# A change to a kernel

A Trainium2 kernel in Tile for eight cores. Each change is traced through the code before it is run; then its result is given, and at the end why.

## The inputs

From the reference program:

~~~python
D_MODEL = 1024
BATCH = 1
SEQ = 512
DEPTH = 1
CONV_DIM = 512
CONV_WIDTH = 3
N_HEADS = 16
N_KV_HEADS = 4
HEAD_DIM = 64
GROUP = N_HEADS // N_KV_HEADS
CMP_LEN = 32
CMP_STRIDE = 16
CMP_HIDDEN = 256
SEL_LEN = 64
SEL_TOP = 16
WINDOW = 512
Q_BLOCK = 64
N_NSA_BRANCHES = 3
D_FF = -(-8 * D_MODEL // (3 * 256)) * 256
EPS = 1e-6
Q_COLS = N_HEADS * HEAD_DIM
KV_COLS = N_KV_HEADS * HEAD_DIM
IN_SIZES = (CONV_DIM, CONV_DIM, CONV_DIM, Q_COLS,
            KV_COLS, KV_COLS, KV_COLS, KV_COLS, KV_COLS, KV_COLS,
            N_NSA_BRANCHES * N_HEADS, D_MODEL, D_MODEL)
IN_COLS = sum(IN_SIZES)
kernel_name = "hybrid_shortconv_nsa_gated_merge"
_drawn_inputs = setup_float32
def setup_float32(seed: int = 0) -> dict:
    key = jax.random.key(0)
    ks = jax.random.split(key, 20)
    L = DEPTH
    nrm = lambda k, shape, fan_in: jax.random.normal(k, shape, jnp.float32) * (fan_in ** -0.5)
    gain = lambda k, shape: 1.0 + 0.05 * jax.random.normal(k, shape, jnp.float32)
    return {
        "x": jax.random.normal(ks[0], (BATCH, SEQ, D_MODEL), jnp.float32),
        "w_in": nrm(ks[1], (L, D_MODEL, IN_COLS), D_MODEL),
        "conv_w": nrm(ks[2], (L, CONV_WIDTH, CONV_DIM), CONV_WIDTH),
        "w_conv_out": nrm(ks[3], (L, CONV_DIM, D_MODEL), CONV_DIM),
        "cmp_pos_k": 0.1 * jax.random.normal(ks[4], (L, CMP_LEN, HEAD_DIM), jnp.float32),
        "cmp_w1_k": nrm(ks[5], (L, CMP_LEN * HEAD_DIM, CMP_HIDDEN), CMP_LEN * HEAD_DIM),
        "cmp_w2_k": nrm(ks[6], (L, CMP_HIDDEN, HEAD_DIM), CMP_HIDDEN),
        "cmp_pos_v": 0.1 * jax.random.normal(ks[7], (L, CMP_LEN, HEAD_DIM), jnp.float32),
        "cmp_w1_v": nrm(ks[8], (L, CMP_LEN * HEAD_DIM, CMP_HIDDEN), CMP_LEN * HEAD_DIM),
        "cmp_w2_v": nrm(ks[9], (L, CMP_HIDDEN, HEAD_DIM), CMP_HIDDEN),
        "w_attn_out": nrm(ks[10], (L, Q_COLS, D_MODEL), Q_COLS),
        "w_o": nrm(ks[11], (L, D_MODEL, D_MODEL), D_MODEL),
        "g_mix": gain(ks[12], (L, D_MODEL)),
        "g_ffn": gain(ks[13], (L, D_MODEL)),
        "w_gate": nrm(ks[14], (L, D_MODEL, D_FF), D_MODEL),
        "w_up": nrm(ks[15], (L, D_MODEL, D_FF), D_MODEL),
        "w_down": nrm(ks[16], (L, D_FF, D_MODEL), D_FF),
        "g_final": gain(ks[17], (D_MODEL,)),
    }
def setup_float32(seed=0):
    import zlib
    import numpy as np
    out = dict(_drawn_inputs(seed))
    spreads = {}
    factors = {'cmp_pos_k': 32.685, 'cmp_pos_v': 3.527}
    for name, (base, spread) in spreads.items():
        noise = np.random.default_rng([zlib.crc32(name.encode()), seed]).standard_normal(out[name].shape)
        drawn = base * np.exp(spread * noise) if base else spread * noise
        out[name] = __import__('jax').numpy.asarray(drawn.astype(out[name].dtype))
    for name, factor in factors.items():
        out[name] = (out[name] * factor).astype(out[name].dtype)
    return out
def setup_inputs():
    return {k: jnp.asarray(v).astype(jnp.bfloat16) for k, v in setup_float32(0).items()}
~~~

## The kernel

This version passes the check below. Parts that the changes do not touch are left out, as marked.

~~~python
from concourse import mybir
import concourse.bass as bass
from concourse.libnrt import PhysicalAddress, get_dma_mask_from_physical, logical_to_physical_core_id
from concourse.masks import make_identity, make_causal_mask
ACT = mybir.ActivationFunctionType
ALU = mybir.AluOpType
AX = mybir.AxisListType
BF = mybir.dt.bfloat16
F32 = mybir.dt.float32
I32 = mybir.dt.int32
ALL8 = ("core_a", "core_b", "hbm")
G8 = [list(range(8))]
EPS = 1e-6
NEG = -1.0e30
def input_shard_spec():
    return {
        "w_gate": (None, None, ALL8),
        "w_up": (None, None, ALL8),
        "w_down": (None, ALL8, None),
    }
def kernel(tc, ins, outs):
    nc = tc.nc
# ... lines 23 to 25 left out
    PE, DVE, SC, GP, SP = nc.tensor, nc.vector, nc.scalar, nc.gpsimd, nc.sync
    pid = nc.partition_id()
    kvh = pid // 2
    with tc.sbuf_pool(name="cst", bufs=1) as C, tc.sbuf_pool(name="wk", bufs=2) as W, \
            tc.sbuf_pool(name="tiny", bufs=4) as T, \
            tc.psum_pool(name="p2", bufs=2) as P, tc.psum_pool(name="p1", bufs=1) as P1:
        def bank(tag, shape=(128, 512), dt=F32):
            return (P if tag in ("pp", "s", "st") else P1).tile(list(shape), dt, name="b_" + tag, tag=tag)
        gm = C.tile([8, 128], BF, name="gm")
        gf = C.tile([8, 128], BF, name="gf")
        pos = C.tile([32, 128], BF, name="pos")
        xtt = C.tile([128, 4, 1024], BF, name="xtt", tag="xt")
        xt = [xtt[:, t, :] for t in range(4)]
        SP.dma_start(out=gm[:], in_=ins["g_mix"][0, :].rearrange("(k p) -> k p", p=128))
        for t in range(4):
            SP.dma_start(out=xt[t], in_=x[0, 128 * t:128 * (t + 1), :])
        def wload(dst, start, n):
            SP.dma_start(out=dst, in_=win[0, :, bass.ds(start, n)].rearrange("(k p) f -> p k f", p=128))
        wq = C.tile([128, 8, 128], BF, name="wq", tag="x_a")
        wkk = C.tile([128, 8, 128], BF, name="wkk", tag="x_b")
        wvg = C.tile([128, 8, 134], BF, name="wvg")
        wg48 = C.tile([128, 8, 48], BF, name="wg48")
        wcv = C.tile([128, 8, 128], BF, name="wcv", tag="x_c")
        wcb = C.tile([128, 8, 128], BF, name="wcb", tag="x_d")
        wh = C.tile([128, 8, 64], BF, name="wh")
        wgc = C.tile([128, 8, 128], BF, name="wgc", tag="x_e")
        wga = C.tile([128, 8, 128], BF, name="wga", tag="x_f")
        w1 = [C.tile([128, 16, 256], BF, name=f"w1{n}", tag=f"w1{n}") for n in "kv"]
        w2 = [C.tile([128, 2, 64], BF, name=f"w2{n}") for n in "kv"]
# ... lines 55 to 62 left out
        SP.dma_start(out=gf[:], in_=ins["g_ffn"][0, :].rearrange("(k p) -> k p", p=128))
        SP.dma_start(out=pos[0:16, :], in_=ins["cmp_pos_k"][0].rearrange("(j p) d -> j (p d)", p=2))
        SP.dma_start(out=pos[16:32, :], in_=ins["cmp_pos_v"][0].rearrange("(j p) d -> j (p d)", p=2))
# ... lines 66 to 71 left out
        cw = C.tile([64, 3], BF, name="cw")
# ... lines 73 to 76 left out
        wco = C.tile([64, 8, 1024], BF, name="wco")
        SP.dma_start(out=wco[:], in_=ins["w_conv_out"][0].rearrange("(r p) f -> p r f", p=64))
        xo = C.tile([128, 512], BF, name="xo")
        xr = x[0].rearrange("(t s a) f -> t s a f", s=8, a=16)
        for hf in range(2):
# ... lines 82 to 84 left out
        wao = C.tile([128, 8, 1024], BF, name="wao")
        wo = C.tile([128, 8, 1024], BF, name="wo")
        for hf in range(2):
            SP.dma_start(out=wao[:, 4 * hf:4 * hf + 4, :], in_=ins["w_attn_out"][0, 512 * hf:512 * hf + 512, :].rearrange("(r p) f -> p r f", p=128))
        for hf in range(2):
            SP.dma_start(out=wo[:, 4 * hf:4 * hf + 4, :], in_=ins["w_o"][0, 512 * hf:512 * hf + 512, :].rearrange("(r p) f -> p r f", p=128))
        wg = C.tile([128, 8, 352], BF, name="wg")
        wu = C.tile([128, 8, 352], BF, name="wu")
        wd = C.tile([128, 3, 1024], BF, name="wd")
        gfin = C.tile([128, 256], BF, name="gfin")
        idn = C.tile([128, 128], BF, name="idn")
        make_identity(nc, idn[:])
        warm = C.tile([128, 1], F32, name="warm")
        epst = C.tile([128, 1], F32, name="epst")
        DVE.memset(epst[:], EPS)
        SC.activation(warm[:], epst[:], ACT.Sqrt)
        onesf = C.tile([128, 128], F32, name="onesf")
        DVE.memset(onesf[:], 1.0 / 1024)
        one1 = C.tile([1, 1], F32, name="one1")
        DVE.memset(one1[:], 1.0)
        cm = C.tile([128, 128], BF, name="cm")
        make_causal_mask(nc, cm[:], mask_val=NEG)
        cmT = C.tile([128, 128], BF, name="cmT")
        GP.memset(cmT[:], 0.0)
        GP.affine_select(out=cmT[:], in_=cmT[:], compare_op=ALU.is_ge, fill=NEG, base=0, pattern=[[1, 128]], channel_multiplier=-1)
        kaug = [C.tile([128, 512], BF, name=f"kaug{b}") for b in range(2)]
        qaug = [C.tile([128, 512], BF, name=f"qaug{h}") for h in range(2)]
# ... lines 112 to 116 left out
        vaug = C.tile([128, 2, 4, 65], BF, name="vaug")
        GP.memset(vaug[:], 1.0)
        mc = C.tile([128, 4, 32], F32, name="mc")
        GP.memset(mc[:], 0.0)
        GP.affine_select(out=mc[:], in_=mc[:], compare_op=ALU.is_ge, fill=NEG, base=-31, pattern=[[128, 4], [-16, 32]], channel_multiplier=1)
        vcb = C.tile([64, 128], BF, name="vcb")
        GP.memset(vcb[:], 0.0)
        upad = C.tile([64, 514], BF, name="upad")
        GP.memset(upad[:, 0:2], 0.0)
        quad = C.tile([128, 4, 32], F32, name="quad")
        pairf = C.tile([128, 64], F32, name="pairf")
        def periodic(ap, period, value):
            GP.memset(ap, 0.0)
            for o in range(0, 128, period):
                GP.affine_select(out=ap, in_=ap, compare_op=ALU.not_equal, fill=value, base=-o,
                                 pattern=[[0, n] for n in ap.shape[1:-1]] + [[-1, period]], channel_multiplier=1)
        gmT = C.tile([128, 8], F32, name="gmT")
        gfT = C.tile([128, 8], F32, name="gfT")
        posT = C.tile([128, 32], BF, name="posT")
        nT = C.tile([128, 8, 512], BF, name="nT", tag="big0")
        oT = C.tile([128, 8, 64], BF, name="oT")
        bcv = C.tile([64, 8, 64], BF, name="bcv")
        Gc = C.tile([128, 8, 64], BF, name="Gc")
        Ga = C.tile([128, 8, 64], BF, name="Ga")
        oA = C.tile([128, 8, 64], BF, name="oA")
        bA = C.tile([64, 8, 64], BF, name="bA")
        GcA = C.tile([128, 8, 64], BF, name="GcA")
        GaA = C.tile([128, 8, 64], BF, name="GaA")
        perm = lambda ap: ap.rearrange("p (t s a) -> p t s a", t=4, s=8)
        own = lambda ap: ap.rearrange("p s (t a) -> p t s a", t=4)
        with tc.manual_schedule(engines={mybir.EngineType.PE, mybir.EngineType.DVE, mybir.EngineType.Activation}):
            dum = bank("o")
            def spin(n):
                for _ in range(n):
                    PE.matmul(dum[:, 0:128], lhsT=idn[:], rhs=idn[:], start=True, stop=True)
            spin(8)
            ss = C.tile([128, 4], F32, name="ss")
            pg = bank("m", (128, 64), BF)
            PE.transpose(pg[:, 0:8], gm[:], idn[0:8, 0:8])
            DVE.tensor_copy(gmT[:], pg[:, 0:8])
            for t in range(4):
                jk = W.tile([128, 1024], BF, name="jk", bufs=1)
                SC.activation(jk[:], xt[t], ACT.Square, accum_out=ss[:, t:t + 1])
                pt = bank("pp" if t % 2 else "s", (128, 8, 128), BF)
                for k in range(8):
                    PE.transpose(pt[:, k, :], xt[t][:, 128 * k:128 * k + 128], idn[:])
                if t == 3:
                    rv = C.tile([128, 4], F32, name="rv")
# ... lines 165 to 170 left out
            rh = C.tile([128, 4], F32, name="rh")
# ... lines 172 to 174 left out
            dg = C.tile([128, 4, 128], F32, name="dg", tag="f0")
            for t in range(4):
                DVE.tensor_scalar(dg[:, t], idn[:], rv[:, t:t + 1], 1024.0, op0=ALU.mult, op1=ALU.mult)
            def proj(w, m):
                ps = bank("pp")
                for k in range(8):
                    PE.matmul(ps[0:m, :], lhsT=w[:, k, :], rhs=nT[:, k, :], start=(k == 0), stop=(k == 7))
                return ps
            def mul(out, a, b):
                DVE.tensor_tensor(out, a, b, op=ALU.mult)
            R = C.tile([128, 512], F32, name="R")
# ... lines 186 to 202 left out
            msum = C.tile([128, 2, 32], BF, name="msum")
# ... lines 204 to 208 left out
            R2 = C.tile([64, 512], F32, name="R2")
            GP.tensor_tensor(R2[:], R[0:64, :], R[0:64, :], op=ALU.mult)
            blk = [C.tile([128, 16, 32], BF, name=f"blk{n}") for n in "kv"]
            gat = C.tile([128, 4, 6], F32, name="gat")
            negm = [C.tile([128, 4, 2], BF, name=f"negm{h}") for h in range(2)]
            osum = C.tile([128, 4, 128], F32, name="osum")
            osb = C.tile([128, 4, 128], BF, name="osb")
            obc = C.tile([128, 4, 2, 64], F32, name="obc")
            kcm = C.tile([64, 32], BF, name="kcm")
            ge = C.tile([128, 4, 32], BF, name="ge")
            z = C.tile([128, 4, 32], F32, name="z")
            pce = C.tile([128, 4, 2, 32], BF, name="pce")
            ic = C.tile([128, 4, 2], F32, name="ic")
            def stage_cv():
                ps = bank("pp")
                for k in range(8):
                    PE.matmul(ps[:], lhsT=wcv[:, k, :], rhs=nT[:, k, :], start=(k == 0), stop=(k == 7))
                    yield
                cvt = C.tile([128, 512], BF, name="cvt")
                mul(cvt[:], ps[:], R[:])
                for i in range(2):
                    src = cvt[64 * i:64 * i + 64, :]
                    for p in range(2):
                        for jj in range(2):
                            ap = src[:, 16 * jj:16 * jj + 496].rearrange("d (n j p) -> d j n p", j=8, p=2)[:, :, :, p]
                            (SC.copy if jj and i == 0 else GP.tensor_copy)(blk[i][64 * p:64 * p + 64, 8 * jj:8 * jj + 8, 0:31], ap)
            def stage_v():
                for t2 in range(2):
                    pv = bank("mo"[t2], (128, 2, 134))
                    for t in range(2):
                        for k in range(8):
                            tt = 2 * t2 + t
                            PE.matmul(pv[:, t, :], lhsT=nT[:, k, 128 * tt:128 * tt + 128], rhs=wvg[:, k, :], start=(k == 0), stop=(k == 7))
                            if k % 4 == 3:
                                yield
                    for t in range(2):
                        tt = 2 * t2 + t
                        SC.activation(vaug[:, :, tt, 0:64], pv[:, t, 0:128].rearrange("p (b d) -> p b d", b=2), ACT.Copy, scale=rv[:, tt:tt + 1])
                        SC.activation(gat[:, tt, :], pv[:, t, 128:134], ACT.Tanh, scale=rh[:, tt:tt + 1])
                DVE.tensor_scalar(gat[:], gat[:], 0.5, 0.5, op0=ALU.mult, op1=ALU.add)
            hs = C.tile([64, 512], BF, name="hs")
            bs = C.tile([64, 512], BF, name="bs")
            u0 = C.tile([64, 512], F32, name="u0")
            def stage_h():
                ph = bank("pp")
                for k in range(8):
                    PE.matmul(ph[0:64, :], lhsT=wh[:, k, :], rhs=nT[:, k, :], start=(k == 0), stop=(k == 7))
                    yield
                SC.copy(hs[:], ph[0:64, :])
            def stage_conv():
                pc = bank("pp")
                for k in range(8):
                    PE.matmul(pc[:], lhsT=wcb[:, k, :], rhs=nT[:, k, :], start=(k == 0), stop=(k == 7))
                    yield
                cwf = C.tile([64, 3], F32, name="cwf")
                GP.tensor_copy(cwf[:], cw[:])
                mul(u0[:], pc[0:64, :], hs[:])
                yield
                mul(bs[:], pc[64:128, :], R[64:128, :])
                GP.tensor_tensor(upad[:, 2:514], u0[:], R2[:], op=ALU.mult)
                yield
                yield
                yield
                cv = C.tile([64, 512], F32, name="cv")
                DVE.tensor_scalar(cv[:], upad[:, 0:512], cwf[:, 0:1], None, op0=ALU.mult)
                yield
                DVE.scalar_tensor_tensor(u0[:], in0=upad[:, 1:513], scalar=cwf[:, 1:2], in1=cv[:], op0=ALU.mult, op1=ALU.add)
                yield
                DVE.scalar_tensor_tensor(cv[:], in0=upad[:, 2:514], scalar=cwf[:, 2:3], in1=u0[:], op0=ALU.mult, op1=ALU.add)
                GP.tensor_tensor(own(bcv[:]), perm(cv[:]), perm(bs[:]), op=ALU.mult)
            def stage_gate(w, dst, eng):
                ps = bank("pp")
                for k in range(8):
                    PE.matmul(ps[:], lhsT=w[:, k, :], rhs=nT[:, k, :], start=(k == 0), stop=(k == 7))
                    yield
                tg = W.tile([128, 512], F32, name="tg")
                mul(tg[:], ps[:], R[:])
                SC.activation(tg[:], tg[:], ACT.Tanh, scale=0.5)
                eng.tensor_scalar(own(dst[:]), perm(tg[:]), 0.5, 0.5, op0=ALU.mult, op1=ALU.add)
            def stage_pos():
                pg2 = bank("m", (128, 64), BF)
                PE.transpose(pg2[:, 0:8], gf[:], idn[0:8, 0:8])
                PE.transpose(pg2[:, 32:64], pos[:], idn[0:32, 0:32])
                DVE.tensor_copy(gfT[:], pg2[:, 0:8])
                DVE.tensor_copy(posT[:], pg2[:, 32:64])
                for i in range(2):
                    GP.tensor_copy(blk[i][:, :, 31:32], posT[:, 16 * i:16 * i + 16].unsqueeze(2))
                yield
            def stage_hid(i):
                pc = bank("mo"[i], (128, 2, 32))
                for hc in range(2):
                    for j in range(16):
                        PE.matmul(pc[:, hc, :], lhsT=w1[i][:, j, 128 * hc:128 * hc + 128], rhs=blk[i][:, j, :], start=(j == 0), stop=(j == 15))
                        if j % 8 == 7:
                            yield
                pcb = T.tile([128, 2], F32, name="pcb")
                DVE.tensor_copy(pcb[:], pc[:, :, 31])
                DVE.tensor_tensor(z[:, 2 * i:2 * i + 2, :], pc[:], pcb[:].unsqueeze(2).to_broadcast([128, 2, 32]), op=ALU.add)
            def stage_gelu():
                z2 = C.tile([128, 4, 32], F32, name="z2")
                mul(z2[:], z[:], z[:])
                DVE.tensor_scalar(z2[:], z2[:], 0.044715, 1.0, op0=ALU.mult, op1=ALU.add)
                mul(z2[:], z2[:], z[:])
                th = C.tile([128, 4, 32], F32, name="th")
                SC.activation(th[:], z2[:], ACT.Tanh, scale=0.7978845608028654)
                DVE.scalar_tensor_tensor(ge[:], in0=th[:], scalar=1.0, in1=z[:], op0=ALU.add, op1=ALU.mult)
                ge2 = C.tile([128, 2, 2, 32], BF, name="ge2")
                for d in range(2):
                    GP.tensor_copy(ge2[:, :, d, :], ge[:, 2:4, :])
                yield
                yield
                yield
                pk = bank("m", (64, 128))
                for hc in range(2):
                    PE.matmul(pk[:, 0:32], lhsT=w2[0][:, hc, :], rhs=ge[:, hc, :], start=(hc == 0), stop=(hc == 1))
                for hc in range(2):
                    PE.matmul(pk[:, 64:128], lhsT=ge2[:, hc, :, :].rearrange("p a b -> p (a b)"), rhs=w2[1][:, hc, :], start=(hc == 0), stop=(hc == 1))
                DVE.tensor_scalar(kcm[:], pk[:, 0:32], 0.5, None, op0=ALU.mult)
                SC.activation(vcb[0:32, 0:64], pk[0:32, 64:128], ACT.Copy, scale=0.5)
                SC.activation(vcb[32:64, 64:128], pk[32:64, 64:128], ACT.Copy, scale=0.5)
            def stage_cscore():
                sc = bank("o", (128, 4, 2, 32))
                for t in range(4):
                    for h in range(2):
                        PE.matmul(sc[:, t, h, :], lhsT=qaug[h][0:64, 128 * t:128 * t + 128], rhs=kcm[:], start=True, stop=True)
                sm = C.tile([128, 4, 2, 32], F32, name="sm")
                DVE.tensor_tensor(sm[:], sc[:], mc[:].unsqueeze(2).to_broadcast([128, 4, 2, 32]), op=ALU.add)
                mx = C.tile([128, 4, 2], F32, name="mxc")
                DVE.tensor_reduce(mx[:], sm[:], axis=AX.X, op=ALU.max)
                DVE.tensor_scalar(mx[:], mx[:], -1.0e20, None, op0=ALU.max)
                DVE.tensor_tensor(sm[:], sm[:], mx[:].unsqueeze(3).to_broadcast([128, 4, 2, 32]), op=ALU.subtract)
                SC.activation(pce[:], sm[:], ACT.Exp, scale=0.125)
                dc = C.tile([128, 4, 2], F32, name="dc")
                DVE.tensor_reduce(dc[:], pce[:], axis=AX.X, op=ALU.add)
                DVE.tensor_scalar(ic[:], dc[:], 1e-30, None, op0=ALU.max)
                DVE.reciprocal(ic[:], ic[:])
                mul(ic[:], ic[:], gat[:, :, 0:2])
                yield
            def stage_cout():
                pct = bank("m", (64, 512), BF)
                for t in range(4):
                    PE.transpose(pct[:, 128 * t:128 * t + 128], pce[:, t].rearrange("p h n -> p (h n)"), idn[:])
                pcs = C.tile([64, 512], BF, name="pcs")
                SC.copy(pcs[:], pct[:])
                yield
                yield
                yield
                oc = bank("o", (128, 4, 2, 64))
                for t in range(4):
                    PE.matmul(oc[:, t].rearrange("p h d -> p (h d)"), lhsT=pcs[:, 128 * t:128 * t + 128], rhs=vcb[:], start=True, stop=True)
                mul(obc[:], oc[:], ic[:].unsqueeze(3).to_broadcast([128, 4, 2, 64]))
                yield
            def both(a, b):
                a, b = iter(a), iter(b)
                live = [a, b]
                while live:
                    for g in list(live):
                        try:
                            next(g)
                        except StopIteration:
                            live.remove(g)
                            continue
                        yield
            def chain(*gs):
                for g in gs:
                    yield from g
            work = chain(stage_cv(), stage_v(), stage_pos(), stage_h(), stage_hid(0), stage_hid(1),
                         both(stage_conv(), chain(stage_gelu(), stage_cscore())),
                         both(stage_gate(wgc, Gc, GP), stage_cout()))
            def fill(n):
                for _ in range(n):
                    next(work, None)
            def row_max(h, nf, hook=None):
                mt = T.tile([128, 4, 2], F32, name="mt")
                for t in range(4):
                    n = 128 * (t + 1)
                    nb = 2 if t < 2 else 1
                    for b0 in range(0, 2, nb):
                        s = bank("s", (128, nb, 512 // nb))
                        for bi in range(nb):
                            PE.matmul(s[:, bi, 0:n], lhsT=qaug[h][:, n - 128:n], rhs=kaug[b0 + bi][:, 0:n], start=True, stop=False)
                            PE.matmul(s[:, bi, n - 128:n], lhsT=idn[:], rhs=cm[:], start=False, stop=True)
                        DVE.tensor_reduce(mt[:, t, b0:b0 + nb], s[:, :, 0:n], axis=AX.X, op=ALU.max)
                        fill(nf)
                    if t == 1 and hook:
                        hook()
                DVE.tensor_scalar(negm[h][:], mt[:], -1.0, None, op0=ALU.mult)
            def put_max(h):
                nm = bank("o", (66, 512), BF)
                for t in range(4):
                    PE.transpose(nm[64:66, 128 * t:128 * t + 128], negm[h][:, t, :], idn[:])
                SC.copy(qaug[h][64:66, :], nm[64:66, :])
            def scores(h, b, fills):
                pts = []
                for j in range(4):
                    st = bank("st")
                    n = 512 - 128 * j
                    PE.matmul(st[:, 0:n], lhsT=kaug[b][:, 128 * j:128 * j + 128], rhs=qaug[h][:, 128 * j:512], start=True, stop=False)
                    PE.matmul(st[:, 0:128], lhsT=idn[:], rhs=cmT[:], start=False, stop=True)
                    pt = W.tile([128, 512], BF, name=f"pt{j}")
                    SC.activation(pt[:, 0:n], st[:, 0:n], ACT.Exp, scale=0.125)
                    pts.append(pt)
                    fill(fills[j])
                return pts
            def weigh(h, b, pts):
                o = bank("s", (128, 4, 65))
                for t in range(4):
                    for j in range(t + 1):
                        PE.matmul(o[:, t, :], lhsT=pts[j][:, 128 * (t - j):128 * (t - j) + 128], rhs=vaug[:, b, j, :], start=(j == 0), stop=(j == t))
                ir = T.tile([128, 4], F32, name="ir")
                DVE.tensor_scalar(ir[:], o[:, :, 64], 1e-30, None, op0=ALU.max)
                DVE.reciprocal(ir[:], ir[:])
                mul(ir[:], ir[:], gat[:, :, 2 * (b + 1) + h])
                irb = ir[:].unsqueeze(2).to_broadcast([128, 4, 64])
                hsl = slice(64 * h, 64 * h + 64)
                if b == 0:
                    mul(osum[:, :, hsl], o[:, :, 0:64], irb)
                else:
                    ob = W.tile([128, 4, 64], F32, name="ob")
                    mul(ob[:], o[:, :, 0:64], irb)
                    DVE.tensor_tensor((osb if h else osum)[:, :, hsl], osum[:, :, hsl], ob[:], op=ALU.add)
            fill(8)
            row_max(0, 1)
            row_max(1, 2, lambda: put_max(0))
            p00 = scores(0, 0, (2, 3, 2, 2))
            put_max(1)
            p01 = scores(0, 1, (1, 3, 2, 2))
            weigh(0, 0, p00)
            p10 = scores(1, 0, (2, 3, 3, 2))
            weigh(0, 1, p01)
            p11 = scores(1, 1, (2, 3, 3, 2))
            weigh(1, 0, p10)
            fill(100)
            GP.tensor_tensor(osum[:, :, 64:128], osum[:, :, 64:128], obc[:, :, 1, :], op=ALU.add)
            GP.tensor_tensor(osb[:, :, 0:64], osum[:, :, 0:64], obc[:, :, 0, :], op=ALU.add)
            weigh(1, 1, p11)
            work = stage_gate(wga, Ga, DVE)
            fill(7)
            pot = bank("m", (128, 512), BF)
            for t in range(4):
                PE.transpose(pot[:, 128 * t:128 * t + 128], osb[:, t, :], idn[:])
            DVE.tensor_copy(own(oT[:]), perm(pot[:]))
            fill(100)
            with tc.collective(replica_groups=G8, shared_outs=[bA[:], GcA[:], oA[:], GaA[:]], sems=4) as cc:
                for i, (d, s) in enumerate(((bA, bcv), (GcA, Gc), (oA, oT), (GaA, Ga))):
                    inc = cc.remote_dma_broadcast_einops(d[:], s[:], remote_sem=cc.sems[i], rearrange="R p S f -> S p R f")
                    cc.wait_inc(cc.sems[i], inc, acquire=[d[:]])
            DVE.tensor_copy(wg[0:1, 0, 0:1], oT[0:1, 0, 0:1])
            SP.dma_start(out=wg[:], in_=ins["w_gate"][0].rearrange("(k p) f -> p k f", p=128))
            SP.dma_start(out=wu[:], in_=ins["w_up"][0].rearrange("(k p) f -> p k f", p=128))
            SP.dma_start(out=wd[:, 0:2, :], in_=ins["w_down"][0, 0:256, :].rearrange("(k p) f -> p k f", p=128))
            SP.dma_start(out=wd[0:96, 2, :], in_=ins["w_down"][0, 256:352, :])
            for fq in range(4):
                SP.dma_start(out=gfin[32 * fq:32 * fq + 32, :], in_=ins["g_final"][256 * fq:256 * fq + 256].partition_broadcast(32))
            xoT = C.tile([128, 2, 4, 64], BF, name="xoT")
            pxo = bank("pp", (128, 4, 2, 64), BF)
            for c in range(4):
                PE.transpose(pxo[:, c].rearrange("p h i -> p (h i)"), xo[:, 128 * c:128 * c + 128], idn[:])
            DVE.tensor_copy(xoT[:].rearrange("p h c i -> p c h i"), pxo[:])
            yc = bank("pp", (128, 8, 64))
            for c in range(8):
                for r in range(8):
                    PE.matmul(yc[:, c, :], lhsT=wco[:, r, 128 * c:128 * c + 128], rhs=bA[:, r, :], start=(r == 0), stop=(r == 7))
            m1 = C.tile([128, 8, 64], F32, name="m1", tag="x_a")
            mul(m1[:], yc[:], GcA[:])
            phT = [bank("st", (128, 4, 64)) for _ in range(2)]
            for hf in range(2):
                PE.matmul(phT[hf][:].rearrange("p c i -> p (c i)"), lhsT=idn[:], rhs=xoT[:, hf].rearrange("p c i -> p (c i)"), start=True, stop=False)
            mix = C.tile([128, 8, 64], BF, name="mix")
            m2 = C.tile([128, 8, 64], F32, name="m2", tag="x_b")
            for ch in range(2):
                ya = bank("s", (128, 4, 64))
                cs = slice(4 * ch, 4 * ch + 4)
                for c in range(4):
                    for r in range(8):
                        col = 128 * (4 * ch + c)
                        PE.matmul(ya[:, c, :], lhsT=wao[:, r, col:col + 128], rhs=oA[:, r, :], start=(r == 0), stop=(r == 7))
                mul(m2[:, cs, :], ya[:], GaA[:, cs, :])
                DVE.tensor_tensor(mix[:, cs, :], m1[:, cs, :], m2[:, cs, :], op=ALU.add)
            for kh, hf in ((0, 0), (0, 1), (1, 0), (1, 1)):
# ... lines 489 to 492 left out
            gh = [C.tile([128, 4, 64], BF, name=f"gh{i}") for i in range(2)]
            N2 = [C.tile([128, 4, 8, 64], BF, name=f"N2{i}", tag="w1" + "kv"[i]) for i in range(2)]
            rr = C.tile([128, 64], F32, name="rr")
            RR = C.tile([128, 8, 64], F32, name="RR", tag="x_c")
# ... lines 497 to 502 left out
            h32 = C.tile([128, 512], F32, name="h32", tag="x_d")
            DVE.tensor_tensor(h32[:], ph[:], xo[:], op=ALU.add)
            jk2 = C.tile([128, 512], BF, name="jk2")
            ssh = C.tile([128, 1], F32, name="ssh")
            SC.activation(jk2[:], h32[:], ACT.Square, accum_out=ssh[:])
            SC.activation(warm[:], ssh[:], ACT.Sqrt)
            dsq = C.tile([128, 64], F32, name="dsq")
            DVE.tensor_scalar(dsq[:], pairf[:], ssh[:], None, op0=ALU.mult)
            hb = C.tile([128, 512], BF, name="hb")
            SC.copy(hb[:], h32[:])
            hlo = C.tile([128, 512], BF, name="hlo")
            GP.tensor_tensor(hlo[:], h32[:], hb[:], op=ALU.subtract)
            act = C.tile([128, 3, 512], BF, name="act")
            Dtt = C.tile([128, 2, 2, 1024], BF, name="Dtt", tag="xt")
            RS = [C.tile([128, 2, 1024], BF, name=f"RS{i}") for i in range(2)]
            FA = C.tile([128, 2, 8, 256], BF, name="FA", tag="big0")
            FO = [C.tile([128, 256], BF, name=f"FO{i}") for i in range(2)]
            gps = [bank("pp"), bank("pp"), bank("s"), bank("s"), bank("st"), bank("st")]
            ms = (128, 128, 96)
            def gate_up(kh, j, g):
                w = wu if g else wg
                for k in range(4):
                    PE.matmul(gps[2 * j + g][0:ms[j], :], lhsT=w[:, 4 * kh + k, 128 * j:128 * j + ms[j]],
                              rhs=N2[kh][:, k].rearrange("p r i -> p (r i)"), start=(kh == 0 and k == 0), stop=(kh == 1 and k == 3))
            with tc.collective(replica_groups=G8, shared_outs=[N2[0][:], N2[1][:], RR[:]], sems=3) as cc:
                for hf in range(2):
                    i0 = cc.remote_dma_broadcast_einops(N2[hf][:], gh[hf][:], remote_sem=cc.sems[hf], repeat="R p c f -> S p c R f")
                    cc.wait_inc(cc.sems[hf], i0, acquire=[N2[hf][:]])
                gate_up(0, 0, 0)
                gate_up(0, 0, 1)
                pss = bank("m", (128, 64))
                PE.matmul(pss[:], lhsT=onesf[:], rhs=dsq[:], start=True, stop=True)
                SC.activation(rr[:], pss[:], ACT.Sqrt, bias=epst[:])
                DVE.reciprocal(rr[:], rr[:])
                SC.activation(warm[:], rr[:, 0:1], ACT.Silu)
                i2 = cc.remote_dma_broadcast_einops(RR[:], rr[:], remote_sem=cc.sems[2], repeat="R p f -> S p R f")
                cc.wait_inc(cc.sems[2], i2, acquire=[RR[:]])
            GP.memset(FA[:], 0.0)
            for j, g in ((1, 0), (1, 1), (2, 0), (2, 1)):
                gate_up(0, j, g)
            pr = lambda ap: ap.rearrange("p (s t a) -> p s t a", s=8, t=4)
            for j in range(3):
                m = ms[j]
                gate_up(1, j, 0)
                sg = W.tile([128, 512], F32, name="sg")
                RRf = RR[0:m].rearrange("p r i -> p (r i)")
                mul(sg[0:m, :], gps[2 * j][0:m, :], RRf)
                SC.activation(sg[0:m, :], sg[0:m, :], ACT.Silu)
                gate_up(1, j, 1)
                if j == 0:
                    rrow = C.tile([1, 512], F32, name="rrow")
                    GP.tensor_copy(rrow[:].rearrange("p (t r a) -> p t r a", t=4, r=8), RR[0:1].rearrange("p r (t a) -> p t r a", t=4))
                    prt = bank("m", (128, 4))
                    for t in range(4):
                        PE.matmul(prt[:, t:t + 1], lhsT=rrow[:, 128 * t:128 * t + 128], rhs=one1[:], start=True, stop=True)
                    rtok = C.tile([128, 4], F32, name="rtok")
                    DVE.tensor_copy(rtok[:], prt[:])
                    psf = [bank("m", (128, 256)), bank("o", (128, 256))]
                    for p in range(2):
                        for i, src in enumerate((hb, hlo)):
                            for fq in range(4):
                                c0 = 64 * (fq // 2) + 32 * p
                                PE.matmul(psf[p][32 * fq:32 * fq + 32, :], lhsT=idn[:, c0:c0 + 32], rhs=src[:, 256 * (fq % 2):256 * (fq % 2) + 256],
                                          start=(i == 0), stop=False)
                mul(act[0:m, j, :].rearrange("p (t s a) -> p s t a", t=4, s=8), pr(sg[0:m, :]), pr(gps[2 * j + 1][0:m, :]))
            tags = ["pp", "pp", "s", "s", "st", "st", "pp", "pp"]
            for p in range(2):
                grp = [(t, hf, bank(tags[4 * p + 2 * t + hf])) for t in range(2) for hf in range(2)]
                for js in ((0, 1), (2,)):
                    for t, hf, pd in grp:
                        for j in js:
                            tt = 2 * p + t
                            PE.matmul(pd[:], lhsT=act[0:ms[j], j, 128 * tt:128 * tt + 128], rhs=wd[0:ms[j], j, 512 * hf:512 * hf + 512], start=(j == 0), stop=(j == 2))
                for t, hf, pd in grp:
                    dst, sc1 = Dtt[:, p, t, 512 * hf:512 * hf + 512], rtok[:, 2 * p + t:2 * p + t + 1]
                    if hf:
                        SC.activation(dst, pd[:], ACT.Copy, scale=sc1)
                    else:
                        DVE.tensor_scalar(dst, pd[:], sc1, None, op0=ALU.mult)
            SC.activation(warm[:], Dtt[:, 1, 1, 1023:1024], ACT.Square)
            SC.activation(warm[:], epst[:], ACT.Sqrt)
            orr = out[0].rearrange("(t r a) f -> t a r f", t=4, r=8)
            def finish(p):
                for t in range(2):
                    for fq in range(4):
                        PE.matmul(psf[p][32 * fq:32 * fq + 32, :], lhsT=msum[:, t, :], rhs=RS[p][:, t, 256 * fq:256 * fq + 256], start=False, stop=(t == 1))
                ssf = T.tile([128, 1], F32, name="ssf")
                SC.activation(jk2[:, 0:256], psf[p][:], ACT.Square, accum_out=ssf[:])
                psr = bank("st", (128, 1))
                PE.matmul(psr[:], lhsT=quad[:].rearrange("p c i -> p (c i)"), rhs=ssf[:], start=True, stop=True)
                rf = T.tile([128, 1], F32, name="rf")
                SC.activation(rf[:], psr[:], ACT.Sqrt, bias=epst[:])
                DVE.reciprocal(rf[:], rf[:])
                DVE.scalar_tensor_tensor(FO[p][:], in0=psf[p][:], scalar=rf[:], in1=gfin[:], op0=ALU.mult, op1=ALU.mult)
            with tc.collective(replica_groups=G8, shared_outs=[RS[0][:], RS[1][:], FA[:]], sems=4) as cc:
                for p in range(2):
                    i0 = cc.remote_dma_broadcast_einops(RS[p][:], Dtt[:, p], remote_sem=cc.sems[p], rearrange="R (S a) t f -> S (R a) t f")
                    cc.wait_inc(cc.sems[p], i0, acquire=[RS[p][:]])
                for p in range(2):
                    finish(p)
                    for arm in tc.SwitchCoreId([mybir.EngineType.Pool]):
                        me = arm.logical % 8
                        phys = [logical_to_physical_core_id(arm.logical - me + r, arm.node_id_4 & 1, trn_type="TRN2") for r in range(8)]
                        masks = [get_dma_mask_from_physical(c, phys[0]) for c in phys]
                        pa = PhysicalAddress.from_phys(phys[0])
                        cc.remote_dma(FA[:, p, me, :], FO[p][:], remote_sem=cc.sems[2 + p], pid=pa.pnc, routing_id=pa.rid, dma_engine_mask=masks[me])
                        if me == 0:
                            cc.wait_inc(cc.sems[2 + p], sum(bin(m).count("1") for m in masks), acquire=[FA[:, p]])
            for p in range(2):
                for t in range(2):
                    for fq in range(4):
                        p0 = 32 * fq + 16 * t
                        eng = SP if fq % 2 else SC
                        eng.dma_start(out=orr[2 * p + t, :, :, 256 * fq:256 * fq + 256], in_=FA[p0:p0 + 16, p, :, :])
~~~

## The check

Each version is built for the chip and then run in the instruction-level simulator with its race detector on. The run must end, and the outputs must be finite and agree with the reference within bounds. A version can fail by a data race, a semaphore race, a deadlock, NaN or inf, wrong values, a read of memory that it has not written, or a refusal by the build. The simulator fills memory that was never written with NaN and refuses most reads of bytes that still belong to an earlier tile. Tile gives a tile its slot at its first write; tiles of one tag take their slots in the order in which the code first writes them, while other ready work may be reordered; a deadlock over slots is found when the kernel is built. The race detector takes semaphore waits and drains, with what follows from them, as order. Queue order serves between TensorE's matmuls and transposes, except in the row-tile case below; on another engine it does not order a compute instruction's write after an earlier compute instruction's read, whatever the distance. It also counts as data races, when nothing orders them, two engines on one PSUM bank and 32-partition quadrant, reads included; two matmuls from different row tiles of one tiling mode into one bank and quadrant; and two Pool instructions in which different Q7 cores both read or both write the same 16 partitions, the cores being counted from each operand's start partition. A wait on an engine's compute instruction covers its earlier compute instructions. Most reads of SBUF or PSUM bytes last written under another tensor's name are refused, padding included.

## Change 1, to the kernel above

~~~diff
--- before.py
+++ after.py
@@ -144,7 +144,7 @@
         GaA = C.tile([128, 8, 64], BF, name="GaA")
         perm = lambda ap: ap.rearrange("p (t s a) -> p t s a", t=4, s=8)
         own = lambda ap: ap.rearrange("p s (t a) -> p t s a", t=4)
-        with tc.manual_schedule(engines={mybir.EngineType.PE, mybir.EngineType.DVE, mybir.EngineType.Activation}):
+        with tc.manual_schedule(engines={mybir.EngineType.PE, mybir.EngineType.DVE, mybir.EngineType.Activation, mybir.EngineType.Pool}):
             dum = bank("o")
             def spin(n):
                 for _ in range(n):
@@ -246,6 +246,8 @@
                         SC.activation(vaug[:, :, tt, 0:64], pv[:, t, 0:128].rearrange("p (b d) -> p b d", b=2), ACT.Copy, scale=rv[:, tt:tt + 1])
                         SC.activation(gat[:, tt, :], pv[:, t, 128:134], ACT.Tanh, scale=rh[:, tt:tt + 1])
                 DVE.tensor_scalar(gat[:], gat[:], 0.5, 0.5, op0=ALU.mult, op1=ALU.add)
+            cwf = C.tile([64, 3], F32, name="cwf")
+            dcw = C.tile([64, 3, 64], BF, name="dcw")
             hs = C.tile([64, 512], BF, name="hs")
             bs = C.tile([64, 512], BF, name="bs")
             u0 = C.tile([64, 512], F32, name="u0")
@@ -255,27 +257,25 @@
                     PE.matmul(ph[0:64, :], lhsT=wh[:, k, :], rhs=nT[:, k, :], start=(k == 0), stop=(k == 7))
                     yield
                 SC.copy(hs[:], ph[0:64, :])
+                GP.tensor_copy(cwf[:], cw[:])
+                for k in range(3):
+                    GP.tensor_scalar(dcw[:, k, :], idn[0:64, 0:64], cwf[:, k:k + 1], None, op0=ALU.mult)
             def stage_conv():
                 pc = bank("pp")
                 for k in range(8):
                     PE.matmul(pc[:], lhsT=wcb[:, k, :], rhs=nT[:, k, :], start=(k == 0), stop=(k == 7))
                     yield
-                cwf = C.tile([64, 3], F32, name="cwf")
-                GP.tensor_copy(cwf[:], cw[:])
                 mul(u0[:], pc[0:64, :], hs[:])
                 yield
                 mul(bs[:], pc[64:128, :], R[64:128, :])
                 GP.tensor_tensor(upad[:, 2:514], u0[:], R2[:], op=ALU.mult)
-                yield
-                yield
-                yield
-                cv = C.tile([64, 512], F32, name="cv")
-                DVE.tensor_scalar(cv[:], upad[:, 0:512], cwf[:, 0:1], None, op0=ALU.mult)
-                yield
-                DVE.scalar_tensor_tensor(u0[:], in0=upad[:, 1:513], scalar=cwf[:, 1:2], in1=cv[:], op0=ALU.mult, op1=ALU.add)
-                yield
-                DVE.scalar_tensor_tensor(cv[:], in0=upad[:, 2:514], scalar=cwf[:, 2:3], in1=u0[:], op0=ALU.mult, op1=ALU.add)
-                GP.tensor_tensor(own(bcv[:]), perm(cv[:]), perm(bs[:]), op=ALU.mult)
+                for _ in range(6):
+                    yield
+                pcv = bank("pp")
+                for k in range(3):
+                    PE.matmul(pcv[0:64, :], lhsT=dcw[:, k, :], rhs=upad[:, k:k + 512], start=(k == 0), stop=(k == 2))
+                yield
+                mul(own(bcv[:]), perm(pcv[0:64, :]), perm(bs[:]))
             def stage_gate(w, dst, eng):
                 ps = bank("pp")
                 for k in range(8):
@@ -372,8 +372,8 @@
             def chain(*gs):
                 for g in gs:
                     yield from g
-            work = chain(stage_cv(), stage_v(), stage_pos(), stage_h(), stage_hid(0), stage_hid(1),
-                         both(stage_conv(), chain(stage_gelu(), stage_cscore())),
+            work = chain(stage_cv(), stage_v(), stage_pos(), stage_h(),
+                         both(stage_conv(), chain(stage_hid(0), stage_hid(1), stage_gelu(), stage_cscore())),
                          both(stage_gate(wgc, Gc, GP), stage_cout()))
             def fill(n):
                 for _ in range(n):
@@ -394,7 +394,7 @@
                         hook()
                 DVE.tensor_scalar(negm[h][:], mt[:], -1.0, None, op0=ALU.mult)
             def put_max(h):
-                nm = bank("o", (66, 512), BF)
+                nm = bank("s", (66, 512), BF)
                 for t in range(4):
                     PE.transpose(nm[64:66, 128 * t:128 * t + 128], negm[h][:, t, :], idn[:])
                 SC.copy(qaug[h][64:66, :], nm[64:66, :])
@@ -426,7 +426,7 @@
                 else:
                     ob = W.tile([128, 4, 64], F32, name="ob")
                     mul(ob[:], o[:, :, 0:64], irb)
-                    DVE.tensor_tensor((osb if h else osum)[:, :, hsl], osum[:, :, hsl], ob[:], op=ALU.add)
+                    (DVE if h else GP).tensor_tensor((osb if h else osum)[:, :, hsl], osum[:, :, hsl], ob[:], op=ALU.add)
             fill(8)
             row_max(0, 1)
             row_max(1, 2, lambda: put_max(0))
@@ -439,20 +439,34 @@
             p11 = scores(1, 1, (2, 3, 3, 2))
             weigh(1, 0, p10)
             fill(100)
-            GP.tensor_tensor(osum[:, :, 64:128], osum[:, :, 64:128], obc[:, :, 1, :], op=ALU.add)
-            GP.tensor_tensor(osb[:, :, 0:64], osum[:, :, 0:64], obc[:, :, 0, :], op=ALU.add)
-            weigh(1, 1, p11)
-            work = stage_gate(wga, Ga, DVE)
-            fill(7)
-            pot = bank("m", (128, 512), BF)
-            for t in range(4):
-                PE.transpose(pot[:, 128 * t:128 * t + 128], osb[:, t, :], idn[:])
-            DVE.tensor_copy(own(oT[:]), perm(pot[:]))
-            fill(100)
+            xoT = C.tile([128, 2, 4, 64], BF, name="xoT")
+            m1 = C.tile([128, 8, 64], F32, name="m1", tag="x_a")
             with tc.collective(replica_groups=G8, shared_outs=[bA[:], GcA[:], oA[:], GaA[:]], sems=4) as cc:
-                for i, (d, s) in enumerate(((bA, bcv), (GcA, Gc), (oA, oT), (GaA, Ga))):
+                def swap(i, d, s):
                     inc = cc.remote_dma_broadcast_einops(d[:], s[:], remote_sem=cc.sems[i], rearrange="R p S f -> S p R f")
                     cc.wait_inc(cc.sems[i], inc, acquire=[d[:]])
+                GP.tensor_tensor(osum[:, :, 64:128], osum[:, :, 64:128], obc[:, :, 1, :], op=ALU.add)
+                swap(0, bA, bcv)
+                GP.tensor_tensor(osb[:, :, 0:64], osum[:, :, 0:64], obc[:, :, 0, :], op=ALU.add)
+                weigh(1, 1, p11)
+                work = stage_gate(wga, Ga, DVE)
+                fill(8)
+                swap(1, GcA, Gc)
+                pxo = bank("pp", (128, 4, 2, 64), BF)
+                for c in range(4):
+                    PE.transpose(pxo[:, c].rearrange("p h i -> p (h i)"), xo[:, 128 * c:128 * c + 128], idn[:])
+                SC.copy(xoT[:].rearrange("p h c i -> p c h i"), pxo[:])
+                yc = bank("o", (128, 8, 64))
+                for c in range(8):
+                    for r in range(8):
+                        PE.matmul(yc[:, c, :], lhsT=wco[:, r, 128 * c:128 * c + 128], rhs=bA[:, r, :], start=(r == 0), stop=(r == 7))
+                pot = bank("m", (128, 512), BF)
+                for t in range(4):
+                    PE.transpose(pot[:, 128 * t:128 * t + 128], osb[:, t, :], idn[:])
+                DVE.tensor_copy(own(oT[:]), perm(pot[:]))
+                swap(2, oA, oT)
+                fill(100)
+                swap(3, GaA, Ga)
             DVE.tensor_copy(wg[0:1, 0, 0:1], oT[0:1, 0, 0:1])
             SP.dma_start(out=wg[:], in_=ins["w_gate"][0].rearrange("(k p) f -> p k f", p=128))
             SP.dma_start(out=wu[:], in_=ins["w_up"][0].rearrange("(k p) f -> p k f", p=128))
@@ -460,16 +474,6 @@
             SP.dma_start(out=wd[0:96, 2, :], in_=ins["w_down"][0, 256:352, :])
             for fq in range(4):
                 SP.dma_start(out=gfin[32 * fq:32 * fq + 32, :], in_=ins["g_final"][256 * fq:256 * fq + 256].partition_broadcast(32))
-            xoT = C.tile([128, 2, 4, 64], BF, name="xoT")
-            pxo = bank("pp", (128, 4, 2, 64), BF)
-            for c in range(4):
-                PE.transpose(pxo[:, c].rearrange("p h i -> p (h i)"), xo[:, 128 * c:128 * c + 128], idn[:])
-            DVE.tensor_copy(xoT[:].rearrange("p h c i -> p c h i"), pxo[:])
-            yc = bank("pp", (128, 8, 64))
-            for c in range(8):
-                for r in range(8):
-                    PE.matmul(yc[:, c, :], lhsT=wco[:, r, 128 * c:128 * c + 128], rhs=bA[:, r, :], start=(r == 0), stop=(r == 7))
-            m1 = C.tile([128, 8, 64], F32, name="m1", tag="x_a")
             mul(m1[:], yc[:], GcA[:])
             phT = [bank("st", (128, 4, 64)) for _ in range(2)]
             for hf in range(2):
@@ -515,7 +519,7 @@
             act = C.tile([128, 3, 512], BF, name="act")
             Dtt = C.tile([128, 2, 2, 1024], BF, name="Dtt", tag="xt")
             RS = [C.tile([128, 2, 1024], BF, name=f"RS{i}") for i in range(2)]
-            FA = C.tile([128, 2, 8, 256], BF, name="FA", tag="big0")
+            FA = C.tile([128, 2, 2, 1024], BF, name="FA", tag="big0")
             FO = [C.tile([128, 256], BF, name=f"FO{i}") for i in range(2)]
             gps = [bank("pp"), bank("pp"), bank("s"), bank("s"), bank("st"), bank("st")]
             ms = (128, 128, 96)
@@ -540,6 +544,13 @@
             GP.memset(FA[:], 0.0)
             for j, g in ((1, 0), (1, 1), (2, 0), (2, 1)):
                 gate_up(0, j, g)
+            psf = [bank("m", (128, 256)), bank("o", (128, 256))]
+            for p in range(2):
+                for i, src in enumerate((hb, hlo)):
+                    for fq in range(4):
+                        c0 = 64 * (fq // 2) + 32 * p
+                        PE.matmul(psf[p][32 * fq:32 * fq + 32, :], lhsT=idn[:, c0:c0 + 32], rhs=src[:, 256 * (fq % 2):256 * (fq % 2) + 256],
+                                  start=(i == 0), stop=False)
             pr = lambda ap: ap.rearrange("p (s t a) -> p s t a", s=8, t=4)
             for j in range(3):
                 m = ms[j]
@@ -548,23 +559,10 @@
                 RRf = RR[0:m].rearrange("p r i -> p (r i)")
                 mul(sg[0:m, :], gps[2 * j][0:m, :], RRf)
                 SC.activation(sg[0:m, :], sg[0:m, :], ACT.Silu)
+                mul(sg[0:m, :], sg[0:m, :], RRf)
                 gate_up(1, j, 1)
-                if j == 0:
-                    rrow = C.tile([1, 512], F32, name="rrow")
-                    GP.tensor_copy(rrow[:].rearrange("p (t r a) -> p t r a", t=4, r=8), RR[0:1].rearrange("p r (t a) -> p t r a", t=4))
-                    prt = bank("m", (128, 4))
-                    for t in range(4):
-                        PE.matmul(prt[:, t:t + 1], lhsT=rrow[:, 128 * t:128 * t + 128], rhs=one1[:], start=True, stop=True)
-                    rtok = C.tile([128, 4], F32, name="rtok")
-                    DVE.tensor_copy(rtok[:], prt[:])
-                    psf = [bank("m", (128, 256)), bank("o", (128, 256))]
-                    for p in range(2):
-                        for i, src in enumerate((hb, hlo)):
-                            for fq in range(4):
-                                c0 = 64 * (fq // 2) + 32 * p
-                                PE.matmul(psf[p][32 * fq:32 * fq + 32, :], lhsT=idn[:, c0:c0 + 32], rhs=src[:, 256 * (fq % 2):256 * (fq % 2) + 256],
-                                          start=(i == 0), stop=False)
                 mul(act[0:m, j, :].rearrange("p (t s a) -> p s t a", t=4, s=8), pr(sg[0:m, :]), pr(gps[2 * j + 1][0:m, :]))
+            SC.activation(warm[:], epst[:], ACT.Sqrt)
             tags = ["pp", "pp", "s", "s", "st", "st", "pp", "pp"]
             for p in range(2):
                 grp = [(t, hf, bank(tags[4 * p + 2 * t + hf])) for t in range(2) for hf in range(2)]
@@ -574,14 +572,7 @@
                             tt = 2 * p + t
                             PE.matmul(pd[:], lhsT=act[0:ms[j], j, 128 * tt:128 * tt + 128], rhs=wd[0:ms[j], j, 512 * hf:512 * hf + 512], start=(j == 0), stop=(j == 2))
                 for t, hf, pd in grp:
-                    dst, sc1 = Dtt[:, p, t, 512 * hf:512 * hf + 512], rtok[:, 2 * p + t:2 * p + t + 1]
-                    if hf:
-                        SC.activation(dst, pd[:], ACT.Copy, scale=sc1)
-                    else:
-                        DVE.tensor_scalar(dst, pd[:], sc1, None, op0=ALU.mult)
-            SC.activation(warm[:], Dtt[:, 1, 1, 1023:1024], ACT.Square)
-            SC.activation(warm[:], epst[:], ACT.Sqrt)
-            orr = out[0].rearrange("(t r a) f -> t a r f", t=4, r=8)
+                    (SC.copy if hf else DVE.tensor_copy)(Dtt[:, p, t, 512 * hf:512 * hf + 512], pd[:])
             def finish(p):
                 for t in range(2):
                     for fq in range(4):
@@ -605,12 +596,12 @@
                         phys = [logical_to_physical_core_id(arm.logical - me + r, arm.node_id_4 & 1, trn_type="TRN2") for r in range(8)]
                         masks = [get_dma_mask_from_physical(c, phys[0]) for c in phys]
                         pa = PhysicalAddress.from_phys(phys[0])
-                        cc.remote_dma(FA[:, p, me, :], FO[p][:], remote_sem=cc.sems[2 + p], pid=pa.pnc, routing_id=pa.rid, dma_engine_mask=masks[me])
+                        cc.remote_dma_fused([bass.RemoteDMATransfer(dma_engine_mask=masks[me], pieces=[
+                            ([FO[p][32 * fq + 16 * t:32 * fq + 16 * t + 16, :]],
+                             [bass.Dst(FA[16 * me:16 * me + 16, p, t, 256 * fq:256 * fq + 256], rid=pa.rid, pnc=pa.pnc, write_sem=cc.sems[2 + p].sem)])
+                            for fq in range(4) for t in range(2)])])
                         if me == 0:
                             cc.wait_inc(cc.sems[2 + p], sum(bin(m).count("1") for m in masks), acquire=[FA[:, p]])
+            orr = out[0].rearrange("(t q) f -> q t f", q=128)
             for p in range(2):
-                for t in range(2):
-                    for fq in range(4):
-                        p0 = 32 * fq + 16 * t
-                        eng = SP if fq % 2 else SC
-                        eng.dma_start(out=orr[2 * p + t, :, :, 256 * fq:256 * fq + 256], in_=FA[p0:p0 + 16, p, :, :])
+                SP.dma_start(out=orr[:, 2 * p:2 * p + 2, :], in_=FA[:, p])
~~~

### Trace

1. Inventory, in diff order.
- `manual_schedule` gains Pool, so Pool runs in written order.
- `cwf` (moved up) and `dcw` [64,3,64] BF (new) are early tiles, filled by Pool at the end of `stage_h`.
- `stage_conv`: three DVE taps and `cv` go; three matmuls into `pcv` (tag `pp`) and a DVE `mul` into `bcv` come.
- `work`: both `stage_hid` now interleave with `stage_conv`.
- `put_max`: bank `o` becomes `s`.
- `weigh`: the `osum` add for h=0, b=1 goes to Pool.
- First collective: opened earlier, four `swap`s spread out; `pxo`, `yc` (now `o`) and `pot` inside.
- `FA` becomes [128,2,2,1024], tag `big0`.
- `psf` moves before the j loop; `rrow`, `prt`, `rtok` go; `sg` is multiplied by `RRf`; `Dtt` is a plain copy.
- The final send becomes `remote_dma_fused` with 8 pieces; the output takes two SP DMAs.

2. Pool in written order. Could Pool wait on something only a later Pool instruction provides? Pool work in order includes: `stage_cv` copies, `stage_pos` copies, `cwf`, `dcw`, `upad`, `ge2`, the `osum` add, `Gc`, two output adds with `swap(0)` between, `swap(1)`, `swap(2)`, `swap(3)`. The two-engine ping-pong is: `bcv` (DVE) before `swap(0)`, `osb` left half (Pool) after it, then `osb` transposed by PE. `swap(0)` needs only every core's `bcv`, which needs `upad` from earlier on Pool. `swap(2)` needs `oT`, whose Pool half is before it. Every core has the same order, so no cycle of cores appears. Some Pool lines are left out; they are not judged.

3. `dcw`. `GP.tensor_scalar(dcw[:, k, :], idn[0:64, 0:64], cwf[:, k:k + 1], ...)`: operands start at partition 0, all in SBUF, the scalar is fp32 [64,1]. Cores 0 to 3 write `cwf` and the same cores read it. Do different Q7 cores meet? No, all starts are 0. The diagonal holds bf16 weights converted to fp32 and back, so exact.

4. Convolution. For k=0,1,2: `lhsT=dcw[:, k, :]` (64x64), `rhs=upad[:, k:k + 512]`; k=2 ends at column 514, the width. A diagonal stationary gives sum of w_k times `upad[:, k+i]`, the old three taps. Columns 0:2 come from the old memset, 2:514 from `GP.tensor_tensor`. Output 512 fp32 is one bank; start at k=0, same row tile throughout. The final `mul` has one PSUM input, `pcv`, and SBUF `bs`, both legal on VectorE. The writer of `bcv` is now DVE under the same tile name.

5. `pp` slots, two of them. Sequence: `ph`, `pc`, `pcv`, Gc's `ps`, Ga's `ps`, `pxo`. `pcv` takes `ph`'s slot, read by `SC.copy(hs...)` earlier. Gc's `ps` takes `pc`'s slot, both of whose readers precede. Ga's `ps` takes `pcv`'s; `pxo` takes Gc's, read by the `mul` into `tg` before `fill(100)` returned. At `fill(8)` Ga has issued k=0..7 and its `mul` waits for the later `fill(100)`; `pxo` does not need that slot. No circular wait.

6. Banks `m` and `o`, one slot each. The interleave leaves `stage_hid(1)` open in `o` across `fill` calls. Would a main-line use of `o` in PE order stop behind it? `put_max` was the only one, and it now uses `s`. `stage_conv` and `stage_gate` use only `pp`. `hid(0)` m, `hid(1)` o, `pk` m, `sc` o, `pct` m, `oc` o run one after another in a chain. After `fill(100)`, `yc` takes `o` (freed by the `mul` into `obc`) and `pot` takes `m`.

7. `s` slots. The hook runs after t==1's `tensor_reduce`, and `put_max(1)` runs after all of `row_max`. `nm` then waits for a reduce already written. The rows 64:66 written are those copied. Closed.

8. Does each consumer still see its producer emitted first? Up to `stage_h` the chain is unaltered, so `vaug` and `gat` are filled as before. `hid` reads `blk` column 31 after `stage_pos`. `obc`, `Gc`, `bcv` are finished at `fill(100)`, before the collective.

9. `osum`. h=0: DVE writes columns 0:64 with b=0, Pool adds `ob`, Pool forms `osb[:, :, 0:64]`. h=1: DVE writes 64:128, Pool adds `obc`, DVE forms `osb[:, :, 64:128]`. Each is a tracked tile dependence; all starts are partition 0.

10. First collective reads. `yc` reads `bA` after `swap(0)` names `acquire=[bA]`; `mul(m1...)` follows `swap(1)`'s `acquire=[GcA]`. Four semaphores, one per swap, so no two streams share a count. `xoT` is written by `SC.copy` before its use for `phT`; `m1` in `x_a` is first written after `wq` was last read.

11. `psf` order. `pss` in `m` is read by the Sqrt before `psf[0]` takes it; `yc` in `o` is read by `mul(m1...)`. The first write of each 32-partition quadrant has `start=(i == 0)`, per quadrant, so the four column tiles do not clear each other; `finish` continues with `start=False`. `hb`, `hlo` precede.

12. Values in the feed-forward. Old: `silu(g*RR)*u`, scaled after the down product by the token's `rtok`, which is `RR`. New: `sg` times `RRf` before multiplying `u`. A per-token factor commutes with the product over features. Column order is `p r i` on both. In `Dtt` the scale is therefore rightly gone, and the removed `rtok` wait has no other consumer.

13. `FA` mapping. `FO[p]` partition 32*fq+16*t+a goes to `FA[16*me+a, p, t, 256*fq:...]`. First: me=0, fq=0, t=0 from rows 0:16 to rows 0:16. Middle: me=3, fq=2, t=1 from 80:96 to 48:64, columns 512:768. Last: me=7, fq=3, t=1 from 112:128 to 112:128, columns 768:1024. Output row is 128*(2p+t)+16*me+a, as the old `orr` gave. Bytes per partition stay 8192, equal to `nT`. Shapes of the SP DMAs are [128,2,1024] on both sides. All eight senders with eight pieces cover `FA[:, p]`, memset earlier besides.

14. Semaphore of the fused send. `wait_inc` on core 0 still expects the sum of the mask bit counts, yet eight `Dst`s name `write_sem`. Does the fused form raise the count once per engine or once per piece? The Trainium skill's DMA page says each participating engine's last descriptor posts the increment; it does not say how a fused remote list counts. One `RemoteDMATransfer` carries one mask, which suits once per engine, but no printed line settles it. Too many would let the wait pass early. The verdict cannot rest on that unseen behaviour.

15. Blocked Pool at the end: core 0's p=0 wait precedes p=1's send on Pool, while `finish(1)` needs no Pool and both `RS` waits are already past. Peers send p=0 without waiting. It ends.

16. Weighing: no printed line shows a fault. The riskiest new access is the SP read of `FA[:, p]` behind the fused pieces, closed by `cc.wait_inc(... acquire=[FA[:, p]])` if the increments are per engine; next is PE order around `o`, closed by `bank("s", (66, 512), BF)`. The forecast is a pass, with the fused count as the main doubt.

Verdict before the run: it passes the check (chance of passing: 72 in 100).

### Result

The version passed the check.

## Why change 1 passed

A near version deadlocked:

~~~text
concourse.bass_interp.DeadlockException: Deadlock detected!
Tile b_o_681 (needed by I-682, InstMatmult from kernel.py::399) is waiting for a slot of tag 'o' of pool 'p1' (bufs=1); all of that tag's slots are held by b_o_672.
If the tiles on a line above must be live at the same time, raise bufs= for their tag or give some of them another tag.
Core 0, ins I-683, InstMatmult from kernel.py::399 deadlocked waiting for instruction I-682, InstMatmult from kernel.py::399 to start in instruction I-683
Core 0, ins I-684, InstMatmult from kernel.py::399 deadlocked waiting for instruction I-683, InstMatmult from kernel.py::399 to start in instruction I-684
[cut]
~~~

From that version to this one:

~~~diff
--- before.py
+++ after.py
@@ -395,5 +395,5 @@
                 DVE.tensor_scalar(negm[h][:], mt[:], -1.0, None, op0=ALU.mult)
             def put_max(h):
-                nm = bank("o", (66, 512), BF)
+                nm = bank("s", (66, 512), BF)
                 for t in range(4):
                     PE.transpose(nm[64:66, 128 * t:128 * t + 128], negm[h][:, t, :], idn[:])
~~~

The fragile place is `put_max(1)`, once the work chain interleaves `stage_conv()` with both `stage_hid` stages. Counting `next` calls, 35 precede it: 8, then 6 and 12 in the two `row_max` calls, then 9 in `scores(0, 0, ...)`. The first 25 yields are those of `stage_cv`, `stage_v`, `stage_pos` and `stage_h`; from 26, `both` alternates. Step 35 ends `stage_hid(0)` and yields inside `stage_hid(1)`, whose tile `bank("mo"[i], ...)` holds the only `o` slot with three more yields and its two DVE reads unwritten.

In the near version `nm` asked for `o` there. PE runs in written order, so the transposes into `nm` stood in front of the rest of `stage_hid(1)`'s matmuls, and the slot is freed only after those and the two DVE reads. That fits the message: `b_o_681` waits, "all of that tag's slots are held by b_o_672" (the message gives no stage, but by the count only `stage_hid(1)`'s tile is open in `o` there, and its eight matmuls before the first yield fit the eight numbers between 672 and 681).

`nm = bank("s", (66, 512), BF)` avoids this: both `s` slots are freed by `tensor_reduce` instructions already written. Before the change, `stage_hid(1)` ran at yields 30 to 33 and its tail at 34, so `o` was free at 35.

The rule, a one-slot tag under written order, comes from the code and the message. The cycle is found at build, so nothing reaches a chip.

The trace in hindsight. Step 6 decided it: it saw `stage_hid(1)` open in `o` and `put_max` moved to `s`, though without counting the fills.

Step 2 is false in "`upad`, `ge2`": `ge2` is written at step 43, `upad` at 44. Its "needs only every core's `bcv`" is also too much for Pool: the send pushes this core's `bcv`, and the later readers of `bA` wait for the peers' pushes. Nothing hangs on either.

Step 15 is false in "core 0's p=0 wait precedes p=1's send on Pool" and "both `RS` waits are already past": `wait_inc` executes nothing by default; later accesses to `acquire=` buffers wait.

Step 14's doubt about the fused count is settled for the simulator only. Step 10's last read of `wq` rested on left-out lines.

To carry over. When generator stages are interleaved under a manual schedule, count the `next` calls to each main-line use of a single-slot PSUM tag and check that no suspended stage still holds that slot.
